# A change to a kernel

A Trainium2 kernel in raw Bass. Each change is traced through the code before it is run; then its result is given, and at the end why.

## The inputs

From the reference program:

~~~python
D_MODEL = 1024
BATCH = 1
SEQ = 1024
DEPTH = 1
RWKV_HEAD = 64
D_RWKV = D_MODEL // 2
N_RWKV_HEADS = D_RWKV // RWKV_HEAD
DECAY_LORA = 64
AAA_LORA = 64
GATE_LORA = 160
LN_X_EPS = 64e-5
D_CONV = D_MODEL // 2
CONV_WIDTH = 3
N_MEM = 256
N_XHEADS = 4
XHEAD_DIM = D_MODEL // N_XHEADS
D_FF = 4 * D_MODEL
RMS_EPS = 1e-6
SPLITS = (D_RWKV, D_RWKV, D_RWKV, DECAY_LORA, AAA_LORA, GATE_LORA,
          D_CONV, D_CONV, D_CONV,
          D_MODEL, D_MODEL)
D_IN = sum(SPLITS)
RWKV_COLS = 3 * D_RWKV + DECAY_LORA + AAA_LORA + GATE_LORA
CHUNK = 64
SB_BLOCK = 128
EPS = 1e-6
DN_HEADS = 4
DN_DK = 128
DN_DV = 128
DN_CONV = 4
SB_HEADS = 8
SB_DH = 64
DN_WIDTH = DN_HEADS * DN_DV
SB_WIDTH = SB_HEADS * SB_DH
N_BRANCH = 2
A_QKV1 = 2 * DN_HEADS * DN_DK + DN_WIDTH
A_Z1 = A_QKV1 + DN_WIDTH
A_B1 = A_Z1 + DN_HEADS
A_A1 = A_B1 + DN_HEADS
B_QKV1 = A_A1 + 3 * SB_WIDTH
B_Z1 = B_QKV1 + SB_WIDTH
G1 = B_Z1 + N_BRANCH * D_MODEL
PROJ_WIDTH = G1
_drawn_inputs = setup_inputs
def setup_inputs(seed=0):
    out = dict(first_inputs(seed))
    for name, value in second_inputs(seed + 1).items():
        if name != "x":
            out[name + "_2"] = value
    return out
def setup_inputs(seed=0):
    import zlib
    import numpy as np
    out = dict(_drawn_inputs(seed))
    spreads = {}
    factors = {'b_gate': 8.0,
     'w_lora_w': 8.0,
     'a0': 5.452,
     'k_k': 3.851,
     'k_a': 3.616,
     'ln_x_w': 3.795,
     'ln_x_b': 8.0,
     'norm_xattn': 8.0,
     'norm_mem': 6.83,
     'norm_gain_2': 4.627,
     'b_gate_2': 8.0,
     'dn_out_gain_2': 8.0,
     'sb_q_gain_2': 8.0,
     'sb_k_gain_2': 8.0}
    for name, (base, spread) in spreads.items():
        noise = np.random.default_rng([zlib.crc32(name.encode()), seed]).standard_normal(out[name].shape)
        drawn = base * np.exp(spread * noise) if base else spread * noise
        out[name] = __import__('jax').numpy.asarray(drawn.astype(out[name].dtype))
    for name, factor in factors.items():
        out[name] = (out[name] * factor).astype(out[name].dtype)
    return out
~~~

## The kernel

This version passes the check below. Parts that the changes do not touch are left out, as marked.

~~~python
from contextlib import ExitStack
import concourse.bass as bass
from concourse import mybir
F32 = mybir.dt.float32
F32R = mybir.dt.float32r
ALU = mybir.AluOpType
ACT = mybir.ActivationFunctionType
AX_X = mybir.AxisListType.X
P = 128
SEQ = 1024
HALF = 512
D = 1024
# ... lines 13 to 42 left out
    def wait(self, eng, value=None):
# ... lines 44 to 60 left out
class Weights:
    def __init__(self, core, sources, turns, shift=0):
        self.core, self.sources, self.turns, self.shift = core, sources, turns, shift
# ... lines 64 to 135 left out
    def multiply_early(self, pe, parts, hi, lo, before, banks=None):
# ... lines 137 to 187 left out
    def done(self, eng, i, u):
        eng.wait_ge(self.core.tile_done, self.t0 + i * self.per + (u + 1))
# ... lines 190 to 202 left out
    def __init__(self, c, name, weights, dst, gain=None):
        self.c, self.name, self.weights, self.dst = c, name, weights, dst
# ... lines 205 to 212 left out
    def round(self, act, k):
        c = self.c
        act.activation(self.dst[0][:, k], c.x[:, k], ACT.Copy, scale=self.gain(k)).then_inc(self.rounded, 1)
# ... lines 216 to 312 left out
    c.w_hi = sb("w_hi", [P, 3, KT, P], F32R)
# ... lines 314 to 356 left out
def add_product(c, name, weights, src, late=None):
# ... lines 358 to 362 left out
    with nc.Block() as block:
# ... lines 364 to 398 left out
        def _(dve):
            for k in range(KT):
                weights.done(dve, k // 2, k % 2)
# ... lines 402 to 414 left out
class LastProjection:
    def __init__(self, c, w, merged):
# ... lines 417 to 426 left out
        self.rounded, self.split, self.done, self.taken = (c.sem(f"last_{n}") for n in ("rounded", "split", "done", "taken"))
# ... lines 428 to 461 left out
    def run(self, out):
        c = self.c
        with c.nc.Block() as block:
# ... lines 465 to 491 left out
            def _(pe):
                for k in range(2, KT):
                    pe.wait_ge(self.split, k + 1)
                    for t in range(TILES):
                        last = self.products(pe, 0, k, t)
                        if k == KT - 1:
                            last.then_inc(self.done, 1)
                for t in range(TILES):
# ... lines 500 to 502 left out
                    last.then_inc(self.done, 1)
            @block.vector
            def _(dve):
                for n in range(2 * TILES):
                    t = n % TILES
                    dve.wait_ge(self.done, n + 1)
# ... lines 509 to 511 left out
HK = KT // 2
# ... lines 513 to 596 left out
    def round(self, act, o):
        if o >= self.total:
            return
        kind, unit, m, count = self.place(o)
        wait(act, self.used, o - RING + 1)
        at_unit, src = self.source(o)
        if kind == "pair" and m in self.SUMS:
            act.wait_ge(self.pooled, count + self.SUMS[m])
        else:
            self.wait_loaded(act, at_unit)
        act.copy(self.hi(o)[:], src).then_inc(self.rounded, 1)
# ... lines 608 to 641 left out
        w_hi, w_lo = self.hi(o), self.lo(o)
# ... lines 643 to 649 left out
    def plain_tile(self, pe, k, banks, hi, lo, before=None):
# ... lines 651 to 664 left out
    def multiply_early(self, pe, parts, hi, lo, before, banks=None):
# ... lines 666 to 701 left out
def xo_mlp(c, s, src, late):
# ... lines 703 to 716 left out
    formed = {n: c.sem(f"mlp_t{n}_formed") for n in (2, 3, 4)}
# ... lines 718 to 738 left out
    with nc.Block() as block:
# ... lines 740 to 760 left out
        def _(pe):
# ... lines 762 to 793 left out
            def down_first(g):
                o, done = s.down_op(g, 0), 8 * g
# ... lines 796 to 801 left out
                for k in range(HK):
                    for place, h in enumerate(down_halves(0)):
                        pe.wait_ge(hid_ready, done + (4, 4, 7 - h, 6 + 2 * (1 - h))[k] if k != 2 else done + (5, 7)[h])
# ... lines 805 to 824 left out
        def _(act):
            def scaled(n, j, bank):
                act.activation(ps[:, bank], c.x[:, HK + j, half[1]], ACT.Copy, scale=gain(HK + j)).then_inc(zed[n], 1)
            def round_t(n, t, j, bank):
                act.wait_ge(formed[n], j + 1)
# ... lines 830 to 943 left out
        def _(dve):
# ... lines 945 to 957 left out
            def form_t2(j):
# ... lines 959 to 961 left out
                less(j, 0, t2_bank[j]).then_inc(formed[2], 1)
            def form_t3(j):
                dve.wait_ge(zed[3], j + 1)
                less(j, 1, t3_bank[j]).then_inc(formed[3], 1)
            def form_t4(j):
                dve.wait_ge(t_split[2], j + 1)
                less(HK + j, 0, t2_bank[j]).then_inc(formed[4], 1)
            def split_t(n, t, j, bank):
                dve.wait_ge(t_rounded[n], j + 1)
                dve.tensor_tensor(t[1][:, j], ps[:, bank], t[0][:, j].bitcast(F32), ALU.subtract).then_inc(t_split[n], 1)
            def split_t4(j):
                split_t(4, t4, j, t2_bank[j])
            def split_t3(j):
                split_t(3, t3, j, t3_bank[j])
            for k in range(KT):
# ... lines 977 to 984 left out
                else:
# ... lines 986 to 992 left out
                    split_t(2, t2, j, t2_bank[j])
# ... lines 994 to 1093 left out
class LoraTail:
    def __init__(self, c, weights):
        self.c, self.weights = c, weights
    def act_copy(self, act, plain, mu):
        c = self.c
        self.weights.done(act, 0, 2)
# ... lines 1100 to 1109 left out
def rwkv_features(c):
# ... lines 1111 to 1114 left out
    weights = Weights(c, [lambda i, o=o: tile(i, 1, o) for o in order], CT)
# ... lines 1116 to 1148 left out
    def build(scan_in, tail):
        weights.begin()
        with nc.Block() as block:
# ... lines 1152 to 1243 left out
            def _(act):
# ... lines 1245 to 1258 left out
                def copy(i, n):
                    weights.done(act, i, n)
# ... lines 1261 to 1359 left out
def make_masks(c, pool, temp, masks, done):
# ... lines 1361 to 1374 left out
    for b in range(2):
        blk = slice(BLOCK * b, BLOCK * (b + 1))
        pool.tensor_copy(masks[blk, 0:PER_BLOCK], level[blk, 0:PER_BLOCK, blk]).then_inc(done, 1)
        for n, src in enumerate((c.ident, c.upper, c.upper_eq)):
            pool.tensor_copy(masks[blk, PER_BLOCK + n], src[blk, blk]).then_inc(done, 1)
# ... lines 1380 to 1428 left out
    for bank, buf, which in ((banks[1], t, 0), (banks[2], t_t, 1)):
# ... lines 1430 to 2100 left out
class HalfSums:
    def __init__(self, c, name, places, raw, banks, inplace=False):
# ... lines 2103 to 2110 left out
        self.formed, self.rounded, self.split = ({n: c.sem(f"{name}_t{n}_{what}") for n in (1, 2, 3, 4)}
                                                 for what in ("formed", "rounded", "split"))
# ... lines 2113 to 2116 left out
    def pool_form(self, pool, j):
# ... lines 2118 to 2123 left out
        pool.tensor_tensor(raw, raw, self.h(1, j, 0), ALU.subtract).then_inc(self.formed[1], 1)
    def first_split(self, eng, j):
        eng.wait_ge(self.rounded[1], j + 1)
        eng.tensor_tensor(self.t[1][1][:, j], self.raw[j % len(self.raw)][:], self.t[1][0][:, j].bitcast(F32), ALU.subtract).then_inc(self.split[1], 1)
# ... lines 2128 to 2130 left out
    def act_round(self, act, n, j):
        act.wait_ge(self.formed[{3: 2, 2: 4}.get(n, n)], j + 1)
        act.copy(self.t[n][0][:, j], self.raw[j % len(self.raw)][:] if n == 1 else self.c.ps[:, self.banks[n]]).then_inc(self.rounded[n], 1)
    def dve_form(self, dve, n, j):
# ... lines 2135 to 2139 left out
        else:
            dve.wait_ge(self.formed[3 if n == 2 else 2], j + 1)
# ... lines 2142 to 2152 left out
        ins.then_inc(self.formed[n], 1)
# ... lines 2154 to 2167 left out
    def multiply_early(self, pe, parts, hi, lo, before, banks=None):
# ... lines 2169 to 2174 left out
def first_gates(c, w_in, bias):
    nc, ps, name = c.nc, c.ps, "mix"
    gate_tile_of, conv_tile_of = tile_of(w_in, RWKV_COLS + 3 * D_RWKV), tile_of(w_in, RWKV_COLS)
    weights = EarlyPart(c, [lambda i, u=u: gate_tile_of(0, 1, u // 2 + (u % 2) * KT) for u in range(4)], 1)
    weights.slots = 2
    out = scratch(c, f"{name}_gates", [2, KT, P, SEQ])
    half = [slice(0, HALF), slice(HALF, SEQ)]
    def build(following):
# ... lines 2183 to 2199 left out
        gated, h12_read = c.sem(f"{name}_gated"), c.sem(f"{name}_h12_read")
# ... lines 2201 to 2222 left out
        with nc.Block() as block:
# ... lines 2224 to 2271 left out
            def _(pool):
# ... lines 2273 to 2278 left out
                weights.done(pool, 0, 2)
                s.pool_products(pool, 0, before_third=lambda: weights.done(pool, 0, 3))
# ... lines 2281 to 2287 left out
            def _(pe):
# ... lines 2289 to 2295 left out
                for u in range(4):
# ... lines 2297 to 2301 left out
                    elif u == 3:
                        between(u)(0)
                        weights.part(pe, out_banks, c.h_hi, c.h_lo, range(HK), u).then_inc(h12_read, 1)
# ... lines 2305 to 2346 left out
                        side.pe_spreads(pe, n)
                    s.product(pe, o + 5, ps[:, C], *b22, start=False).then_inc(s.used, 1)
                    pe.wait_ge(xcopied, 3 * p + 3)
                    s.product(pe, o + 6, ps[:, DD], *t.at(4), start=False, before=after_split(4)).then_inc(s.used, 1)
                for p in range(n_pairs):
                    pair(p)
                pe.wait_ge(free[1], n_pairs - n_gates)
                pe.wait_ge(free[2], n_pairs - n_gates)
                pe.wait_ge(side.split, 2 * CT)
                def before(k):
                    if k >= CT:
                        pe.wait_ge(split, (4, 4, 7, 8)[k - CT])
                following.multiply_early(pe, [([ps[:, 0], ps[:, 1]], range(CT)), ([ps[:, 2], ps[:, 3]], range(CT, KT))],
                                         c.br_hi, c.br_lo, before)
            @block.scalar
            def _(act):
                def gate_tile(u):
                    weights.done(act, 0, u)
                    for h in range(2):
                        wait(act, stored[2 * (u % 2) + h], 16 * (u // 2))
                    act.activation(sig[u % 2][:], ps[:, 2 * (u % 2):2 * (u % 2) + 2].rearrange("p b n -> p (b n)"), ACT.Sigmoid,
                                   bias=vec(c, bias, u // 2 + (u % 2) * KT)).then_inc(gated, 1)
                def finished(p, m):
                    if m == 1:
                        act.wait_ge(xadded, 2 * p + 2)
                    else:
                        act.wait_ge(s.used, s.PAIR_OPS * p + places[m][2] + 1)
                def gate_quarter(p, m):
                    n, h, product = places[m]
                    g, k = row(p, n)
                    finished(p, m)
                    act.wait_ge(stored[2 * n + h], 16 * (2 + p))
                    act.activation(sig[n][:, half[h]], ps[:, bank(p, m)], ACT.Sigmoid, bias=vec(c, bias, k + g * KT)).then_inc(gated, 1)
                def copy_quarter(p, m):
                    finished(p, m)
                    q = p - n_gates
                    wait(act, ended, q - q // 3)
                    act.copy(u_in[places[m][1]][:, 2:HALF + 2], ps[:, bank(p, m)]).then_inc(free[m], 1)
                def round_quarter(p, m):
                    n, h, product = places[m]
                    q = (p - n_gates) // 3
                    i = conv_at(p, n)[1]
                    act.wait_ge(made, 4 * q + m + 1)
                    act.copy(c.br_hi[:, CT + i, half[h]], y[:, i, half[h]]).then_inc(rounded, 1)
                def seed_u(p):
                    A, E, B, C, DD = banks(p)
                    act.wait_ge(s.used, s.PAIR_OPS * p + 1)
                    wait(act, xadded, 2 * p)
                    if p == 0:
                        act.wait_ge(gated, 4)
                    act.copy(ps[:, B], ps[:, A]).then_inc(xcopied, 1)
                def keep_fifth(p):
                    act.wait_ge(s.used, s.PAIR_OPS * p + 2)
                    wait(act, xadded, 2 * p)
                    act.copy(fifth[:], ps[:, banks(p)[1]]).then_inc(xcopied, 1)
                def seed_last(p):
                    A, E, B, C, DD = banks(p)
                    act.wait_ge(s.used, s.PAIR_OPS * p + 5)
                    if p <= n_gates:
                        act.wait_ge(gated, gates_until(p - 1, 3))
                    else:
                        act.wait_ge(free[3], p - n_gates)
                    act.copy(ps[:, DD], ps[:, B]).then_inc(xcopied, 1)
                act.wait_ge(c.x_spilled, 16 * KT)
                t.act_begin(act, 0)
                t.act_round(act, 3, 0)
                t.act_round(act, 2, 0)
                t.act_round(act, 4, 0)
                t.act_begin(act, 1)
                gate_tile(0)
                side.act_square(act, 0)
                t.act_round(act, 3, 1)
                t.act_round(act, 2, 1)
                side.act_root(act, 0)
                t.act_round(act, 4, 1)
                t.act_begin(act, 2)
                gate_tile(1)
                side.act_late(act, 0)
                side.act_square(act, 1)
                t.act_round(act, 3, 2)
# ... lines 2427 to 2449 stand in the diff
                        side.act_square(act, n)
                    seed_u(p)
                    s.round(act, o + 4)
                    keep_fifth(p)
                    if p == 1:
                        side.act_square(act, n)
                    if p > 1:
                        side.act_root(act, n)
                    s.round(act, o + 5)
                    if p == 1:
                        side.act_root(act, n)
                    s.round(act, o + 6)
                    if p == 0:
                        side.act_late(act, 1)
                    gate_quarter(p, 0)
                    s.round(act, o + 7)
                    if p == 0:
                        side.act_square(act, n)
                    seed_last(p)
                    if p == 0:
                        side.act_root(act, n)
                    s.round(act, o + 8)
                    if p:
                        side.act_late(act, n)
                    gate_quarter(p, 1)
                    s.round(act, o + 9)
                    gate_quarter(p, 2)
                    s.round(act, o + 10)
                    gate_quarter(p, 3)
                    if p == 0:
                        side.act_late(act, n)
                for p in range(n_gates, n_pairs):
                    o, last = s.PAIR_OPS * p, products_of(p)
                    seed_u(p)
                    s.round(act, o + 4)
                    keep_fifth(p)
                    s.round(act, o + 5)
                    s.round(act, o + 6)
                    if not last:
                        copy_quarter(p, 0)
                    s.round(act, o + 7)
                    if last:
                        round_quarter(p, 0)
                    seed_last(p)
                    s.round(act, o + 8)
                    if last:
                        round_quarter(p, 1)
                    s.round(act, o + 9)
                    if last:
                        round_quarter(p, 2)
                    else:
                        copy_quarter(p, 2)
                    s.round(act, o + 10)
                    if last:
                        round_quarter(p, 3)
            @block.vector
            def _(dve):
                v = c.v_steps
                def form(j, *which):
                    for n in which:
                        t.dve_form(dve, n, j)
                def split_t(j, *which):
                    for n in which:
                        t.dve_split(dve, n, j)
                def add_fifth(p):
                    A, E, B, C, DD = banks(p)
                    dve.wait_ge(s.used, s.PAIR_OPS * p + 3)
                    dve.wait_ge(xcopied, 3 * p + 2)
                    if p <= n_gates:
                        dve.wait_ge(gated, gates_until(p - 1, 2 if p else 3))
                    else:
                        dve.wait_ge(free[2], p - n_gates)
                    dve.tensor_tensor(ps[:, C], ps[:, B], fifth[:], ALU.add).then_inc(xadded, 1)
                def end_fifth(p):
                    A, E, B, C, DD = banks(p)
                    dve.wait_ge(s.used, s.PAIR_OPS * p + 5)
                    dve.wait_ge(xcopied, 3 * p + 3)
                    dve.tensor_tensor(ps[:, E], ps[:, B], fifth[:], ALU.add).then_inc(xadded, 1)
                def finished(p, m):
                    if m == 1:
                        dve.wait_ge(xadded, 2 * p + 2)
                    else:
                        dve.wait_ge(s.used, s.PAIR_OPS * p + places[m][2] + 1)
                def scale_u(p, m):
                    h = places[m][1]
                    finished(p, m)
                    dve.wait_ge(free[0 if h == 0 else 2], p - n_gates + 1)
                    ins = dve.tensor_tensor(u_in[h][:, 2:HALF + 2], u_in[h][:, 2:HALF + 2], ps[:, bank(p, m)], ALU.mult)
                    ins.then_inc(free[m], 1)
                    dve.wait_ge(free[m], p - n_gates + 1)
                def taps(p):
                    i, q = conv_at(p, 0)[1], (p - n_gates) // 3
                    dve.wait_ge(padded, 1)
                    if p == n_gates:
                        for sem in stored:
                            dve.wait_ge(sem, 16 * (2 + n_gates))
                        dve.wait_ge(side.split, 2 * CT)
                    v.mark(dve.tensor_copy(u_in[1][:, 0:2], u_in[0][:, HALF:HALF + 2]))
                    v.wait(dve)
                    for h in range(2):
                        u, acc = u_in[h], ps[:, 6 + h]
                        v.mark(dve.tensor_scalar(acc, u[:, 2:HALF + 2], vec(c, "conv_w", i + 2 * CT), None, ALU.mult))
                        for tap in (1, 0):
                            v.wait(dve)
                            ins = dve.scalar_tensor_tensor(out=acc if tap else y[:, i, half[h]], in0=u[:, tap:HALF + tap],
                                                           scalar=vec(c, "conv_w", i + tap * CT), in1=acc, op0=ALU.mult, op1=ALU.add)
                            v.mark(ins)
                    v.wait(dve)
                    dve.sem_inc(ended, 1)
                def gate_y(p, m):
                    n, h, product = places[m]
                    i = conv_at(p, n)[1]
                    finished(p, m)
                    dve.tensor_tensor(y[:, i, half[h]], y[:, i, half[h]], ps[:, bank(p, m)], ALU.mult).then_inc(made, 1)
                    dve.wait_ge(made, 4 * ((p - n_gates) // 3) + m + 1)
                    dve.sem_inc(free[m], 1)
                def split_y(p, m):
                    n, h, product = places[m]
                    q = (p - n_gates) // 3
                    i = conv_at(p, n)[1]
                    dve.wait_ge(rounded, 4 * q + m + 1)
                    dve.tensor_tensor(c.br_lo[:, CT + i, half[h]], y[:, i, half[h]], c.br_hi[:, CT + i, half[h]].bitcast(F32),
                                      ALU.subtract).then_inc(split, 1)
                dve.wait_ge(c.x_spilled, 16 * KT)
                dve.memset(u_in[0][:, 0:2], 0.0).then_inc(padded, 1)
                form(0, 3, 2, 4)
                split_t(0, 3, 2, 4)
                side.dve_centre(dve, 0)
                form(1, 3, 2, 4)
                split_t(1, 3, 2, 4)
                side.dve_invert(dve, 0)
                side.dve_apply(dve, 0)
                side.dve_finish(dve, 0)
# ... lines 2583 to 2593 stand in the diff
                    n = p + 2
                    if p:
                        side.dve_centre(dve, n)
                        add_fifth(p)
                        side.dve_invert(dve, n)
                        side.dve_apply(dve, n)
                        end_fifth(p)
                    else:
                        add_fifth(p)
                        side.dve_finish(dve, 1)
                        side.dve_centre(dve, n)
                        end_fifth(p)
                        side.dve_invert(dve, n)
                        side.dve_apply(dve, n)
                    side.dve_finish(dve, n)
                for p in range(n_gates, n_pairs):
                    add_fifth(p)
                    if products_of(p):
                        gate_y(p, 0)
                        end_fifth(p)
                        gate_y(p, 1)
                        split_y(p, 0)
                        gate_y(p, 2)
                        split_y(p, 1)
                        gate_y(p, 3)
                        split_y(p, 2)
                        split_y(p, 3)
                    else:
                        end_fifth(p)
                        scale_u(p, 1)
                        scale_u(p, 3)
                        taps(p)
    return weights, build
def pair_gates(c, name, w_in, first_column, bias):
    nc, ps = c.nc, c.ps
    tile = tile_of(w_in, first_column)
    weights = EarlyPart(c, [lambda i, u=u: tile(0, 1, u // 2 + (u % 2) * KT) for u in range(4)], 1, shift=1)
    weights.slots = 2
    out = scratch(c, f"{name}_gates", [2, KT, P, SEQ])
    half = [slice(0, HALF), slice(HALF, SEQ)]
    def build(side, late, following):
        nonlocal weights
        weights.begin()
        aux = (c.aux_base + 31) // 32 * 32
        x_base, tail_base = c.h_base - BRANCH, aux + 2 * BRANCH
        s = PairStream(c, name, [tile(0, 1, 2 * i + k + g * KT) for i in range(1, 4) for g in range(2) for k in range(2)],
                       ring=(2, 1, 4, 0, 3), shift=1)
        t = HalfSums(c, name, {1: x_base, 2: x_base + 16384, 3: aux + 16384, 4: aux + BRANCH + 16384}, (tail_base + 14336, tail_base + 16384),
                     banks={3: 5, 2: 6, 4: 7})
        sig = [tail(c, 6144 + 4096 * n, f"{name}_sig{n}", [P, SEQ]) for n in range(2)]
        fifth = tail(c, 18432, f"{name}_fifth", [P, HALF])
        factor = nc.alloc_sbuf_tensor_at(f"{name}_factor", [P, SEQ], F32, offset=c.w_base + 4096 * RING)
        factor_loaded, freed, gated = (c.sem(f"{name}_{n}") for n in ("factor_loaded", "freed", "gated"))
        stored = [c.sem(f"{name}_stored{n}") for n in range(4)]
        xcopied, xadded = c.sem(f"{name}_xcopied"), c.sem(f"{name}_xadded")
        A, E, B, C, DD = 4, 1, 2, 3, 0
        quarters = ((A, 0, 0, 3), (E, 1, 1, 4), (C, 0, 1, 5), (DD, 1, 0, 6))
        b11 = [lambda k, buf=buf: buf[:, k, half[0]] for buf in (c.h_hi, c.h_lo)]
        b21 = [lambda k, buf=buf: buf[:, HK + k, half[0]] for buf in (c.h_hi, c.h_lo)]
        b22 = [lambda k, buf=buf: buf[:, HK + k, half[1]] for buf in (c.h_hi, c.h_lo)]
        n_pairs = s.pairs
        where = lambda p: (1 + p // 2, p % 2)
        def row(p, n):
            i, g = where(p)
            return g, 2 * i + n
        with nc.Block() as block:
            @block.sync
            def _(sp):
                def store_tile(u):
                    sp.wait_ge(gated, u + 1)
                    for h in range(2):
                        sp.dma_start(out[u % 2, u // 2, :, half[h]], sig[u % 2][:, half[h]]).then_inc(stored[2 * (u % 2) + h], 16)
                def store_quarter(p, m):
                    bank, n, h, product = quarters[m]
                    g, k = row(p, n)
                    sp.wait_ge(gated, 4 + 4 * p + m + 1)
                    sp.dma_start(out[g, k, :, half[h]], sig[n][:, half[h]]).then_inc(stored[2 * n + h], 16)
                sp.dma_start(factor[:], late.row.broadcast_to([P, SEQ])).then_inc(factor_loaded, 16)
                side.load(sp, 0)
                for u in (2, 3):
# ... lines 2674 to 2697 left out
            def _(pool):
# ... lines 2699 to 2701 left out
                t.first_split(pool, 0)
                t.first_split(pool, 1)
# ... lines 2704 to 2706 left out
                t.first_split(pool, 2)
                t.first_split(pool, 3)
                weights.done(pool, 0, 2)
# ... lines 2710 to 2762 left out
            def _(act):
# ... lines 2764 to 2787 left out
                t.act_round(act, 3, 0)
                t.act_round(act, 1, 0)
                t.act_round(act, 2, 0)
                t.act_round(act, 4, 0)
                t.act_begin(act, 1)
                t.act_round(act, 1, 1)
                side.act_square(act, 0)
                t.act_round(act, 3, 1)
                side.act_root(act, 0)
                t.act_round(act, 2, 1)
                t.act_round(act, 4, 1)
# ... lines 2799 to 2801 left out
                t.act_round(act, 1, 2)
                gate_tile(1)
                t.act_round(act, 3, 2)
                t.act_round(act, 2, 2)
                t.act_round(act, 4, 2)
                t.act_begin(act, 3)
                side.act_square(act, 1)
                t.act_round(act, 1, 3)
# ... lines 2810 to 2813 left out
                t.act_round(act, 3, 3)
                side.act_late(act, 1)
                t.act_round(act, 2, 3)
                t.act_round(act, 4, 3)
                s.round(act, 2)
                weights.done(act, 0, 3)
# ... lines 2820 to 2847 left out
            def _(dve):
                def evict(u):
                    weights.done(dve, 0, u)
# ... lines 2851 to 2872 left out
                def form(j, *which):
                    for n in which:
                        t.dve_form(dve, n, j)
# ... lines 2876 to 2878 left out
                form(0, 3, 2, 4)
# ... lines 2880 to 2882 left out
                form(1, 3, 2, 4)
# ... lines 2884 to 2888 left out
                form(2, 3, 2, 4)
# ... lines 2890 to 2892 left out
                form(3, 3, 2)
                side.dve_apply(dve, 1)
                form(3, 4)
# ... lines 2896 to 2914 left out
def merge(c, name, w_a, w_b):
    nc = c.nc
    top, low = w_a.rearrange("(k p) n -> p k n", p=P), w_b.rearrange("(k p) n -> p k n", p=P)
    weights = Weights(c, [lambda i, u=u: tuple(w[:, :, bass.ds(i * (2 * P) + u * P, P)] for w in (top, low)) for u in range(2)],
                      KT // 2)
# ... lines 2920 to 2923 left out
    def build(following, x_back=False):
# ... lines 2925 to 2934 left out
        with nc.Block() as block:
# ... lines 2936 to 2998 left out
            def _(dve):
                def turn(i):
                    for u in range(2):
                        gate_a, gate_b = gates[u]
                        weights.done(dve, i, u)
# ... lines 3004 to 3023 left out
class Vectors:
# ... lines 3025 to 3029 left out
    def pieces(self, group):
        d = self.c.dram
        for name, n in VECTORS:
# ... lines 3033 to 3050 left out
            for k, (at_row, src) in enumerate(parts):
                done = 0
                while done < src.shape[0]:
                    s, q = divmod(at_row + done, P)
                    m = min(src.shape[0] - done, P - q)
                    w = src.shape[1]
                    first = k * 64 if name.startswith("sb_") else 0
                    if s == group:
                        yield self.rows[q:q + m, s, first:first + w], src[done:done + m, :]
                    done += m
# ... lines 3061 to 3170 left out
class MemoryKeys:
    TILES = 16
    RAW = 4
    def __init__(self, c, start):
# ... lines 3175 to 3184 left out
        self.rounded, self.split, self.done = c.sem("kv_rounded"), c.sem("kv_split"), c.sem("kv_done")
# ... lines 3186 to 3199 left out
    def round(self, act, j):
        act.wait_ge(self.loaded[j % self.RAW], 16 * (j // self.RAW + 1))
        wait(act, self.done, j - 2)
        act.copy(self.hi[j % 3][:], self.raw[j % self.RAW][:]).then_inc(self.rounded, 1)
# ... lines 3204 to 3207 left out
    def products(self, pe, j):
# ... lines 3209 to 3216 left out
        last.then_inc(self.done, 1)
# ... lines 3218 to 3274 left out
    def round(self, act, k):
        act.wait_ge(self.scaled, k + 1)
        act.copy(self.c.h_hi[:, k], self.whole[k % 2][:]).then_inc(self.rounded, 1)
# ... lines 3278 to 3281 left out
def start_to_loras(c):
# ... lines 3283 to 3298 left out
    weights = Weights(c, [lambda i, u=u: tile(i, 3, 12 + u) for u in range(3)], 1)
# ... lines 3300 to 3304 left out
    def build(following):
        weights.begin()
        with nc.Block() as block:
            @block.sync
            def _(sp):
# ... lines 3310 to 3324 left out
                sp.wait_ge(memory.done, 16)
# ... lines 3326 to 3337 left out
            def _(pool):
                start.pool(pool)
                pool.wait_ge(memory.done, 16)
# ... lines 3341 to 3364 left out
            def _(act):
# ... lines 3366 to 3373 left out
                for j in range(4, 16):
                    memory.round(act, j)
                    if j == 10:
                        act.wait_ge(norm.made, 1)
                        act.wait_ge(memory.done, 8)
# ... lines 3379 to 3387 left out
                act.wait_ge(memory.done, 16)
# ... lines 3389 to 3393 left out
                for u in range(2):
                    weights.done(act, 0, u)
# ... lines 3396 to 3438 left out
def queries(c):
    nc = c.nc
    weights = residual_weights(c, c.dram["w_q"][0])
# ... lines 3442 to 3445 left out
    def build(norm):
        with nc.Block() as block:
# ... lines 3448 to 3465 left out
            def _(dve):
                norm.dve_factor(dve)
                def turn(i):
                    for u in range(2):
                        weights.done(dve, i, u)
# ... lines 3471 to 3666 left out
def second_projections(c, late):
    nc, d = c.nc, c.dram
    w = d["w_in_2"][0]
    kinds, weights = SECOND_KINDS, late.weights
# ... lines 3671 to 3723 left out
    with nc.Block() as block:
# ... lines 3725 to 3951 left out
        def _(dve):
# ... lines 3953 to 3959 left out
            def take(n, i):
                u = kinds.index(n)
                weights.done(dve, i, u)
# ... lines 3963 to 4946 left out
~~~

## The check

Each version is built for the chip and then run in the instruction-level simulator with its race detector on. The run must end, and the outputs must be finite and agree with the reference within bounds. A version can fail by a data race, a semaphore race, a deadlock, NaN or inf, wrong values, a read of memory that it has not written, or a refusal by the build. The simulator fills memory that was never written with NaN and refuses most reads of bytes that still belong to an earlier tile.

## Change 1, to the kernel above

~~~diff
--- before.py
+++ after.py
@@ -2427,23 +2427,22 @@
                 t.act_round(act, 2, 2)
                 t.act_round(act, 4, 2)
                 t.act_begin(act, 3)
+                for m in (0, 1):
+                    s.round(act, m)
+                act.wait_ge(h12_read, 1)
+                for j in range(HK - 1):
+                    act.wait_ge(t.formed[3], j + 1)
+                    t.act_round(act, 1, j)
                 side.act_root(act, 1)
                 gate_tile(2)
-                for m in (0, 1):
-                    s.round(act, m)
-                for j in range(HK):
-                    if j == 0:
-                        act.wait_ge(h12_read, 1)
-                    if j == HK - 1:
-                        t.act_round(act, 3, 3)
-                    act.wait_ge(t.formed[3], j + 1)
-                    t.act_round(act, 1, j)
+                t.act_round(act, 3, 3)
+                t.act_round(act, 1, 3)
                 t.act_round(act, 2, 3)
-                t.act_round(act, 4, 3)
                 weights.done(act, 0, 3)
                 s.round(act, 2)
                 gate_tile(3)
                 s.round(act, 3)
+                t.act_round(act, 4, 3)
                 for p in range(n_gates):
                     o, n = s.PAIR_OPS * p, p + 2
                     if p > 1:
@@ -2583,11 +2582,15 @@
                 side.dve_centre(dve, 1)
                 form(2, 3, 2, 4)
                 split_t(2, 3, 2, 4)
-                form(3, 3, 2, 4)
-                split_t(3, 3, 2)
-                for j in range(HK):
-                    t.first_split(dve, j)
-                split_t(3, 4)
+                form(3, 3)
+                t.first_split(dve, 0)
+                t.first_split(dve, 1)
+                form(3, 2)
+                t.first_split(dve, 2)
+                t.first_split(dve, 3)
+                split_t(3, 2)
+                form(3, 4)
+                split_t(3, 3, 4)
                 side.dve_invert(dve, 1)
                 side.dve_apply(dve, 1)
                 for p in range(n_gates):
~~~

### Trace

1. The diff, in order.
 - ACT, prologue of `first_gates`: `s.round(act, 0)` and `s.round(act, 1)`, then `act.wait_ge(h12_read, 1)`, move ahead of `side.act_root(act, 1)` and `gate_tile(2)`.
 - ACT: the loop of `t.act_round(act, 1, j)` shrinks to j = 0..2 and also moves ahead of them. It keeps `act.wait_ge(t.formed[3], j + 1)`.
 - ACT: after `gate_tile(2)` come `act_round` (3,3), (1,3), (2,3). `act_round(4, 3)` moves behind `s.round(act, 3)`. The explicit `formed[3]` wait for j = 3 goes.
 - DVE: `form(3, 3, 2, 4)` is broken into `form(3, 3)`, `form(3, 2)`, `form(3, 4)`, with the four `first_split` calls and `split_t(3, 2)` between them; `split_t(3, 3, 4)` closes.
 - Semaphores touched include `formed[1..4]`, `rounded[1..4]`, `split[1..4]`, `h12_read`, `gated`. PSUM: `ps[:, banks[n]]` for T2, T3, T4, and gate banks 0 to 3.

2. `h12_read` now precedes `gate_tile(2)`. Can ACT block there while PE waits for that gate? PE raises `h12_read` in the `u == 3` branch, after `between(u)(0)`, with `weights.part(...)`. `gate_tile(u)` reads banks `2 * (u % 2)` and the next, so tile 3 uses banks 2 and 3, which tile 1 used before. `gate_tile(1)` is already behind ACT. Tile 2 uses banks 0 and 1, separate from tile 3. The body of `between` is left out, so any further wait in it is not visible; the bank reuse alone gives no cycle.

3. T1 rounding for j = 0, 1, 2. The printed wait is `act.wait_ge(self.formed[{3: 2, 2: 4}.get(n, n)], j + 1)`. For n = 1 it is `formed[1] >= j + 1`, raised in `pool_form`. The loop also asks `formed[3]` for 1, 2, 3. DVE has run `form(0..2, 3, 2, 4)` by then, so `formed[3]` stands at 3. Values 1, 2, 3 are met with no need for `form(3, 3)`. The pool side is unchanged by the diff.

4. The dropped `formed[3] >= 4` before T1, j = 3. ACT now runs `act_round(3, 3)` just ahead, whose wait maps n = 3 to `formed[2] >= 4`. `form(3, 2)` itself waits `self.formed[3 if n == 2 else 2]`, which is `formed[3] >= 4`. Reaching 4 on `formed[2]` therefore implies `formed[3] >= 4`; the removed wait is covered.

5. DVE's first new stretch against ACT.
 - `form(3, 3)`: `formed[3]` becomes 4.
 - `first_split(dve, 0)` and `(dve, 1)` wait `rounded[1] >= 1` and `>= 2`. ACT raises these in its loop ahead of `act_root(1)`, without anything from `form(3, 2)`.
 - `form(3, 2)` waits `formed[3] >= 4`, met; `formed[2]` becomes 4.
 - `first_split(dve, 2)` waits `rounded[1] >= 3`, raised by the loop's last trip.
 - `first_split(dve, 3)` waits `rounded[1] >= 4`. ACT gives that in `act_round(1, 3)`, behind `gate_tile(2)` and `act_round(3, 3)`. The latter needs `formed[2] >= 4`, already reached. No cycle up to this point, and `rounded[3]` and `rounded[1]` both stand at 4.

6. Next pair: ACT is at `t.act_round(act, 2, 3)`, DVE at `split_t(3, 2)`. What does each need?
 - ACT: n = 2 maps to `self.formed[4]`, so the wait is `formed[4] >= 4`. The copy and `then_inc(self.rounded[2], 1)` follow it.
 - `formed[4]` is raised by `ins.then_inc(self.formed[n], 1)` with n = 4, once per `form(j, 4)`. Before this point DVE has done j = 0, 1, 2, so the value is 3. The fourth comes from `form(3, 4)`.
 - DVE: `def split_t(j, *which)` calls `t.dve_split(dve, n, j)`; `split_t(3, 2)` is j = 3, n = 2, the low part of T2. It stands one line ahead of `form(3, 4)`.

7. Does `dve_split(dve, 2, 3)` wait for the rounding? Its body is left out. Its printed sibling `first_split` has `eng.wait_ge(self.rounded[1], j + 1)` before subtracting `self.t[1][0][:, j]`, and `xo_mlp`'s `split_t` has `dve.wait_ge(t_rounded[n], j + 1)`. The low part is the whole minus the rounded high part, so it depends on ACT's T2 rounding of j = 3. The wait is then `rounded[2] >= 4`, while `rounded[2]` stands at 3 after j = 0, 1, 2.

8. Could another engine raise either count? `formed[4]` for j = 3 comes only from `dve_form`; `pool_form` raises `formed[1]`. `rounded[2]` comes from `act_round(act, 2, j)`, and ACT makes that call for j = 3 only here. The old order had all of `form(3, 3, 2, 4)` before any split of j = 3, so `formed[4]` reached 4 first. In the new order:
 - ACT holds at `formed[4] >= 4`, needing `form(3, 4)`.
 - DVE holds at `rounded[2] >= 4`, needing `act_round(act, 2, 3)`, and has `form(3, 4)` behind it.
 The Trainium skill (PSUM page) states ScalarE and VectorE queues are strict FIFO, so neither can pass its blocked instruction. This is a closed loop of two.

9. Remaining places. `act_round(4, 3)` behind `s.round(act, 3)` waits `formed[4] >= 4` and is never reached. `s.round(act, 2)` and `gate_tile(3)` also stand behind the blocked ACT instruction. `split_t(3, 3, 4)` on DVE would find `rounded[3]` at 4 but stands behind too. T3's reader `form(3, 2)` is ordered before ACT's read of that bank by the `formed[2]` wait, so no bank conflict precedes the stop.

10. Weighing: the moved `h12_read` wait and the T1 rounds close on the printed counts. The T2, j = 3 cycle is independent of timing and involves values 3 against 4 on both sides. The only unseen line is the wait inside `dve_split`, strongly implied by its printed siblings. The forecast is a hang at the end of the fourth sum block.

Verdict before the run: it deadlocks (chance of passing: 3 in 100).

### Result

The version failed with a data race.

~~~text
RaceCondition: Single-core race (core 0)
WRITE(gate_op_hi0_6567) without proper synchronization with prior op READ(w_hi) which is PE instruction #4239, but this WRITE is only synchronized with PE instructions through #4235.
Prior Instruction I-7218 :  PE Matmult out=[dt.float32@ps_set+512:[[4096, 128], [1, 512]]] in=[dt.float32r@h_lo_set+2560:[[8192, 128], [1, 512]], dt.float32r@w_hi_set+256:[[3072, 128], [1, 128]]] start_tensor_calc=False stop_tensor_calc=False tile_size=(128, 128) tile_position=(0, 0) 
Current Instruction I-8607 : ACT TensorCopy wait:S[gate_op_loaded0]>=16 out=[dt.float32r@gate_op_hi0_6567_set:[[512, 128], [1, 512]]] in=[dt.float32@w_raw_set:[[3072, 128], [1, 512]]]  update:S[gate_op_rounded]++1
~~~

## Trying a fix

ACT's I-8607 is `s.round(act, 0)`: it writes `gate_op_hi0`. PE #4239 reads `w_hi` at +256 (slot 0, k = 2) with `h_lo` at +2560 (k = 2, second half); ACT is synchronized with PE only through #4235. With `weights.slots = 2`, units 0 and 2 share slot 0, so this is likely unit 2. The old order ran `gate_tile(2)` first, whose `weights.done(act, 0, 2)` covered the write; moving the rounds ahead lost it. The repair restores that wait ahead of the rounds; naming it there keeps them early, whereas waiting on `h12_read` would rest on left-out PE lines. Behind this race likely stands the cycle of trace steps 6 to 8: `split_t(3, 2)` before `form(3, 4)`, which those two lines swapped remove.

~~~diff
--- before.py
+++ after.py
@@ -2428,4 +2428,5 @@
                 t.act_round(act, 4, 2)
                 t.act_begin(act, 3)
+                weights.done(act, 0, 2)
                 for m in (0, 1):
                     s.round(act, m)
@@ -2589,6 +2590,6 @@
                 t.first_split(dve, 2)
                 t.first_split(dve, 3)
+                form(3, 4)
                 split_t(3, 2)
-                form(3, 4)
                 split_t(3, 3, 4)
                 side.dve_invert(dve, 1)
~~~

The rounds again follow unit 2's completion, and `formed[4]` reaches 4 before DVE waits for T2's last rounding. ACT now blocks on unit 2 before `side.act_root(act, 1)`; PE should not need that root this early, since the old `dve_invert(dve, 1)` stood behind T1 splits that needed `h12_read`. The main risk is the late `act_round(4, 3)`: a left-out PE line may reuse T4's bank by an order that the old place guaranteed. Chance of passing: 73 in 100.

The patched version passed the check.

The pass confirms that both edits together clear the race and end the run; no chip ran the patched version. The restored wait counts `tile_done` up to unit 2, the wait on which `gate_tile(2)` itself relies before it reads unit 2's banks, so it cures the fault; the PE line that raises `tile_done` is left out. It gives up running round 0 before unit 2 is done. The `form(3, 4)` swap was not tested alone: its cycle rests on the left-out wait in `dve_split`.

## Why change 1 failed

Before the change, `weights.done(act, 0, 2)`, the first line of `gate_tile(2)`, held ACT ahead of both rounds. For round 0 `s.round` does not replace it: `wait(act, self.used, o - RING + 1)` protects only the stream's own ring, and the wait on `gate_op_loaded0` that the message shows did not cover PE #4239. The rule comes from the message and the code. A chip would be exposed too: the Trainium skill's overview calls unsynchronised access to the same memory by parallel engines a real hazard.

The trace in hindsight. Step 1 listed the moved rounds, but no step examined what they write. Step 2 tested only whether the moved `h12_read` wait could block, assuming the rounds ahead of it needed nothing. The old order paired `gate_tile(2)` with rounds 0 and 1, and `weights.done(act, 0, 3)` with `s.round(act, 2)`. In `pair_gates`, `offset=c.w_base + 4096 * RING` hints that the ring starts at the weight base. Step 10 skipped the fault met first, and its claim that the only unseen line is the wait inside `dve_split` is false: step 2 had named the left-out body of `between`, and the lines that place the stream in `first_gates` are left out too.

The cycle in steps 6 to 8 is a second fault, likely but never run. The patched version lacks it, because it puts `form(3, 4)` ahead of `split_t(3, 2)`. The race arises earlier in ACT's queue and ended the run first.

To carry over. When a write into reused memory is moved above a helper call, list the waits inside that helper and check that the waits still ahead of the write, its own among them, order it after the earlier uses of those bytes. Do this before following later waits towards a deadlock.
